# A change to a kernel

A Trainium2 kernel in raw Bass. Each change is traced through the code before it is run; then its result is given, and at the end why.

## The inputs

From the reference program:

~~~python
D_MODEL = 1024
BATCH = 1
SEQ = 256
DEPTH = 2
MEM_LEN = 256
XA_HEADS = 4
XA_HEAD_DIM = D_MODEL // XA_HEADS
D_FF = 256 * ((8 * D_MODEL // 3 + 255) // 256)
BRANCH_W = D_MODEL // 2
S5_GROUP = 16
S5_GROUPS = BRANCH_W // S5_GROUP
S5_STATE = 64
LRU_HEADS = 8
LRU_HEAD_DIM = BRANCH_W // LRU_HEADS
LRU_CONV = 4
LRU_C = 8.0
RW_HEAD_DIM = 64
RW_HEADS = BRANCH_W // RW_HEAD_DIM
RW_DECAY_RANK = 64
RW_A_RANK = 64
RW_GATE_RANK = 128
RW_COLS = 3 * BRANCH_W + RW_DECAY_RANK + RW_A_RANK + RW_GATE_RANK
N_BRANCH = 3
IN_COLS = BRANCH_W + 2 * BRANCH_W + RW_COLS + N_BRANCH * D_MODEL
IN_SPLITS = [BRANCH_W, 2 * BRANCH_W, 3 * BRANCH_W, 3 * BRANCH_W + RW_COLS]
RW_SPLITS = [BRANCH_W, 2 * BRANCH_W, 3 * BRANCH_W, 3 * BRANCH_W + RW_DECAY_RANK,
             3 * BRANCH_W + RW_DECAY_RANK + RW_A_RANK]
ALPHA = (2 * DEPTH) ** 0.25
BETA = (8 * DEPTH) ** -0.25
LN_EPS = 1e-5
RW_GN_EPS = 64e-5
kernel_name = "hybrid_s5_rglru_rwkv7_deepnorm_trunk"
~~~

The reference program's inputs, by name, type and shape:

~~~text
x: float32 [1, 256, 1024]
mem: float32 [1, 256, 1024]
ffn1_wg: float32 [2, 1024, 2816]
ffn1_wu: float32 [2, 1024, 2816]
ffn1_wd: float32 [2, 2816, 1024]
ln1_g: float32 [2, 1024]
ln1_b: float32 [2, 1024]
w_in: float32 [2, 1024, 6400]
s5_lam_re: float32 [2, 32, 64]
s5_lam_im: float32 [2, 32, 64]
s5_log_dt: float32 [2, 32]
s5_b_re: float32 [2, 32, 64, 16]
s5_b_im: float32 [2, 32, 64, 16]
s5_c_re: float32 [2, 32, 16, 64]
s5_c_im: float32 [2, 32, 16, 64]
s5_d: float32 [2, 512]
s5_glu_w1: float32 [2, 512, 1024]
s5_glu_w2: float32 [2, 512, 1024]
lru_conv_w: float32 [2, 4, 512]
lru_conv_b: float32 [2, 512]
lru_wa: float32 [2, 8, 64, 64]
lru_ba: float32 [2, 512]
lru_wx: float32 [2, 8, 64, 64]
lru_bx: float32 [2, 512]
lru_lambda: float32 [2, 512]
lru_w_out: float32 [2, 512, 1024]
rw_mu: float32 [2, 1792]
rw_w0: float32 [2, 512]
rw_w_up: float32 [2, 64, 512]
rw_a0: float32 [2, 512]
rw_a_up: float32 [2, 64, 512]
rw_g_up: float32 [2, 128, 512]
rw_k_k: float32 [2, 512]
rw_k_a: float32 [2, 512]
rw_r_k: float32 [2, 8, 64]
rw_ln_g: float32 [2, 512]
rw_ln_b: float32 [2, 512]
rw_w_out: float32 [2, 512, 1024]
mix_w_out: float32 [2, 1024, 1024]
ln2_g: float32 [2, 1024]
ln2_b: float32 [2, 1024]
xa_wq: float32 [2, 1024, 1024]
xa_wkv: float32 [2, 1024, 2048]
xa_wo: float32 [2, 1024, 1024]
ln3_g: float32 [2, 1024]
ln3_b: float32 [2, 1024]
ffn2_wg: float32 [2, 1024, 2816]
ffn2_wu: float32 [2, 1024, 2816]
ffn2_wd: float32 [2, 2816, 1024]
ln4_g: float32 [2, 1024]
ln4_b: float32 [2, 1024]
~~~

## The kernel

This version passes the check below. Parts that the changes do not touch are left out, as marked.

~~~python
from contextlib import ExitStack
import concourse.bass as bass
import numpy as np
from concourse import mybir
ALU = mybir.AluOpType
ACT = mybir.ActivationFunctionType
AX = mybir.AxisListType
F32 = mybir.dt.float32
F32R = mybir.dt.float32r
P = 128
D = 1024
T = 256
# ... lines 13 to 19 left out
NT = T // P
# ... lines 21 to 51 left out
    at, where = start, {}
# ... lines 53 to 107 left out
PIECES = [(kind, j, m) for kind, j in PLAN if kind not in NOT_WEIGHTS for m in range(2)]
# ... lines 109 to 122 left out
def trunk(nc, io, consts, out):
    with ExitStack() as ctx:
# ... lines 125 to 135 left out
        def sem(name, n=None):
            s = nc.alloc_semaphore(name)
            per_layer[s.name] = n
            return s
        def at(s, n):
            return s, layer[0] * per_layer[s.name] + n
# ... lines 142 to 178 left out
        xtok = view(xtok_t, 0, NT, D)
# ... lines 180 to 199 left out
        vm = view(reg_r, 6144, 2, D)
# ... lines 201 to 207 left out
        memtok = view(reg_z, LX_AT, 2, D)
# ... lines 209 to 232 left out
        lnbc = view(work, 0, 2, D)
# ... lines 234 to 248 left out
        col = {}
        used = [0]
        def small_cols(name, n):
# ... lines 252 to 258 stand in the diff
        rstd = [small_cols(f"rstd{t}", 1) for t in range(NT)]
        dt_, xr, rho, th, em, den = (small_cols(n, NS) for n in ("dt", "xr", "rho", "th", "em", "den"))
        ang, rnd, phi, s1, c1, aab = (small_cols(n, NS) for n in ("ang", "rnd", "phi", "s1", "c1", "aab"))
        nre, nim, fr, fi, t1, t2 = (small_cols(n, NS) for n in ("nre", "nim", "fr", "fi", "t1", "t2"))
        lbr, rho2, fr1, fi1 = (small_cols(n, NS) for n in ("lbr", "rho2", "fr1", "fi1"))
        dt_raw = small_cols("dt_raw", 2)
        u_, w_, w2_, pl = (small_cols(n, NW) for n in ("u", "w", "w2", "pl"))
        sp8, sp8n, omka, alam = (small_cols(n, NW) for n in ("sp8", "sp8n", "omka", "alam"))
        pC = small_cols("pC", NQ).rearrange("p (t c) -> p t c", t=NW)
        kkn = small_cols("kkn", 2 * NT * NW)
        nmax, rsum, rinv = (small_cols(n, 2 * XH) for n in ("nmax", "rsum", "rinv"))
        assert used[0] <= 512
        banks = [ctx.enter_context(nc.psum_tensor(f"bank{b}", [P, 512], F32)) for b in range(4)]
        upper = ctx.enter_context(nc.psum_tensor("banks4to7", [P, 2048], F32))
        banks += [upper[:, 512 * b:512 * b + 512] for b in range(4)]
# ... lines 274 to 279 left out
        def rota(kind, j, b=0):
# ... lines 281 to 292 left out
        s_piece = sem("piece_multiplied", len(PIECES))
# ... lines 294 to 311 left out
        s_lny = sem("ln_residual_read", 8)
        s_lnv = sem("ln_variance", 8)
        s_lnr = sem("ln_rstd", 8)
        s_lnb = sem("ln_bias", 4)
# ... lines 316 to 323 stand in the diff
        s_xg = sem("x_tok_gain_applied", 14)
        s_xgd = sem("x_tok_scaled_by_dve", 2)
        s_p1 = sem("prep_dve", 4)
        s_p2 = sem("prep_act", 6)
# ... lines 328 to 392 left out
        s_mean = sem("rwkv_mean", 1)
        s_yc = sem("rwkv_centred", 1)
        s_ysq = sem("rwkv_centred_squared", 1)
        s_var = sem("rwkv_variance", 1)
        s_gnr = sem("rwkv_std", 1)
        s_yrw = sem("rwkv_gated", 1)
# ... lines 399 to 405 stand in the diff
        s_kv = sem("memory_kv_evac", 8)
        s_memT = sem("memory_turned", 4)
        s_memTe = sem("memory_turned_evac", 4)
        s_q = sem("q_evac", 4)
# ... lines 410 to 457 left out
        def source(l, kind, j, m):
            def rows(w, k0, nk, c0, n):
                part = w[l, bass.ds(k0 * P, nk * P), bass.ds(c0, n)]
# ... lines 461 to 464 left out
            if kind in ("d0", "d1", "mix", "wo"):
                w = {"d0": "ffn1_wd", "d1": "ffn2_wd", "mix": "mix_w_out", "wo": "xa_wo"}[kind]
                return rows(io[w], j * 2 + m, 1, 0, D)
            if kind == "v":
                return rows(io["xa_wkv"], ND // 2 * m, ND // 2, D + 256 * j, 256)
            w, c0 = {"g0": ("ffn1_wg", 0), "u0": ("ffn1_wu", 0), "g1": ("ffn2_wg", 0), "u1": ("ffn2_wu", 0),
                     "z": ("w_in", 0), "gate": ("w_in", GATE0), "k": ("xa_wkv", 0),
                     "q": ("xa_wq", 0)}[kind]
            return rows(io[w], 0, ND, j * 256 + (c0 + P * m), P)
        def slot(ring, i, nk, cols):
            return ring[:, i * PIECE:i * PIECE + nk * cols].rearrange("p (k n) -> p k n", k=nk)
        def number(kind, j, m, l=None):
# ... lines 477 to 484 left out
            return ring_hi[:, (f % SPLIT) * PIECE:(f % SPLIT + 1) * PIECE]
        def split_index(kind, j, m=1, ahead=0, l=None, further=True):
            i = min(SPLIT_AT[number(kind, j, m, l)] + ahead, len(SPLITS) - 1)
# ... lines 488 to 493 stand in the diff
            eng.wait_ge(*at(s_piece, INDEX[(kind, j, 1)] + 1))
        class Steps:
            def __init__(self, eng, chain):
                self.eng, self.chain, self.n = eng, chain, {}
            def mark(self, ins, s):
                ins.then_inc(s, 1)
                self.n[s.name] = self.n.get(s.name, 0) + 1
                return self.n[s.name]
            def then(self, ins, s=None):
                s = s or self.chain
                self.eng.wait_ge(s, self.mark(ins, s))
        block = ctx.enter_context(nc.Block())
        @block.sync
        def _(sp):
            sp.dma_start(cst[:, 0:P], consts[:, 0:P]).then_inc(s_pre, 16)
            for t in range(NT):
                sp.dma_start(xtok[:, t, :], io["x"][0, t * P:(t + 1) * P, :]).then_inc(s_prex[t], 16)
            def parameters(l):
# ... lines 512 to 516 left out
                for name, (r0, n) in PCOL_A.items():
                    if name == "log_dt":
                        a = io["s5_log_dt"][l].rearrange("(s g) -> s g", g=2)
                        out.append((dt_raw[r0:r0 + n, :], a, s_par))
                        continue
# ... lines 522 to 524 left out
                    elif name == "conv_w":
# ... lines 526 to 533 left out
                for par in range(2):
                    for g, name in enumerate(("lru_wa", "lru_wx")):
                        out.append((view(wgate, 512 * g, NW, P)[C * par:C * par + C, :, C * par:C * par + C],
                                    io[name][l].rearrange("(t h) i j -> h i t j", h=2)[par], s_raw))
                for g, name in enumerate(("s5_b_re", "s5_b_im")):
# ... lines 539 to 541 left out
                for g, name in enumerate(("s5_c_re", "s5_c_im")):
# ... lines 543 to 547 left out
            def piece(l, n):
                kind, j, m = PIECES[n]
                n += l * len(PIECES)
                if n >= RAW:
                    sp.wait_ge(s_piece, n - RAW + 1)
                src, nk, cols = source(l, kind, j, m)
                sp.dma_start(slot(raw, n % RAW, nk, cols), src).then_inc(s_w[n % RAW], 16)
            for l in range(L):
                params = parameters(l)
                if l == 0:
# ... lines 558 to 562 left out
                    for n in range(RAW, len(PIECES)):
                        piece(0, n)
                        for dst, src, s in params[:13 if n < RAW + 2 else 4]:
                            sp.dma_start(dst, src).then_inc(s, 16)
                        del params[:13 if n < RAW + 2 else 4]
                else:
                    for n in range(len(PIECES)):
                        piece(l, n)
                        for dst, src, s in params[4 * n:4 * n + 4]:
                            sp.dma_start(dst, src).then_inc(s, 16)
            for t in range(NT):
                sp.wait_ge(s_last[t], 1)
                sp.dma_start(out[0, t * P:(t + 1) * P, :], xtok[:, t, :]).then_inc(s_out, 16)
            sp.wait_ge(s_out, 16 * NT)
        @block.tensor
        def _(pe):
            mm = nc.tensor.matmul
            def claim(kind, j, b=0):
# ... lines 581 to 583 left out
                elif layer[0]:
                    s, v = released(*max((x for x in ROTA if ROTA_AT[x] % 4 == r), key=ROTA_AT.get))
                    pe.wait_ge(*at(s, v - per_layer[s.name]))
                return banks[r % 4]
            def take(kind, j, m):
                n = number(kind, j, m)
                who, i = LO_AT[n]
# ... lines 591 to 599 stand in the diff
                    n = number(kind, j, m)
                    loaded(pe, n)
                    w, o = slot(raw, n % RAW, NW, 256), claim(kind, j, m)
                    for c in range(2):
                        for k in range(NW):
                            last = mm(o[:, c * T:(c + 1) * T], w[:, k, c * P:(c + 1) * P], src[:, k, :],
                                      start=(k == 0), stop=(k == NW - 1))
                elif kind in WIDE:
# ... lines 608 to 611 left out
                    for k in range(ND):
                        mm(both, hi[:, k, :], xT_both[:, :, k, :], start=(k == 0), stop=(k == ND - 1), skip_group_check=True)
                    lo = take(kind, j, m)[1]
                    for k in range(ND):
                        last = mm(o[:, 0:T], lo[:, k, :], src[0][:, k, :], start=False, stop=(k == ND - 1),
                                  skip_group_check=True)
                else:
# ... lines 619 to 622 left out
                    for i, k in enumerate(range(ND) if kind == "k" else (4, 5, 0, 1, 6, 7, 2, 3)):
                        if ready is not None and i % 2 == 0:
                            ready(k // 2)
                        last = mm3(o[:, m * T:(m + 1) * T], [x[:, k, :] for x in w], [x[:, k, :] for x in src],
                                   i == 0, i == ND - 1)
                last.then_inc(s_piece, 1)
            def first_chunk(kind, j, n):
                order, wide = (4, 5, 6, 7, 0, 1, 2, 3), kind in WIDE
                ws, os = [], []
                for m in range(2):
# ... lines 633 to 635 left out
                    ws.append(take(kind, j, m))
                    for i, k in enumerate(order):
                        if m == 0 and i % 2 == 0:
                            if n is None:
                                pe.wait_ge(s_preA if k < 4 else s_preD, k // 2 % 2 + 1)
                            elif k < 4:
# ... lines 642 to 644 left out
                        for w in ws[m]:
                            mm(os[m][0], w[:, k, :], xT[0][:, k, :], start=((wide or m == 0) and i == 0 and w is ws[m][0]),
                               stop=(wide and i == ND - 1 and w is ws[m][1]), skip_group_check=True)
                for m in range(2):
                    for i, k in enumerate(order):
                        if m == 0 and i % 2 == 0:
                            if n is None:
                                pe.wait_ge(s_preX, i // 2 + 1)
                            elif k < 4:
# ... lines 654 to 656 left out
                        last = mm(os[m][1], ws[m][0][:, k, :], xT[1][:, k, :], start=False,
                                  stop=(i == ND - 1), skip_group_check=True)
                    last.then_inc(s_piece, 1)
            def by_channel(kind, j, src, ready=None):
                half_chunk(kind, j, 0, src, ready)
                half_chunk(kind, j, 1, src)
            def token_piece(kind, j, m, src, first):
                w = take(kind, j, m)
# ... lines 665 to 671 stand in the diff
                    return token_last(kind, j, src)
                for m in range(2):
# ... lines 674 to 688 stand in the diff
                        if kind == "g0" and j == 0 and layer[0] == 0:
                            first_chunk(kind, j, None)
                            pe.wait_ge(s_cst, 16)
                        elif kind[0] == "g" and j == 0:
# ... lines 693 to 695 left out
                    elif kind == "cT":
                        turn_bc("cT", (0, 1))
                    elif kind == "rowsT":
# ... lines 699 to 704 left out
                    else:
                        if j == 0 and (i or layer[0]):
                            pe.wait_ge(*at(s_lny, 3 * NT * i))
                        pe.wait_ge(*at(s_hl, i * (NF // 2) + j + 1))
                        by_token(kind, j, hT, j == 0, j == NF // 2 - 1)
            def ln_turn(n, between=None):
                def turn(t, d):
# ... lines 712 to 727 stand in the diff
                for b in bs:
                    o, src = claim(kind, 0, b), (c_bd if kind == "cT" else b_bd)[b]
                    pe.wait_ge(*at(s_p3, b + 1 + (2 if kind == "bT" else 0)))
                    for t in range(NW):
                        last = nc.tensor.transpose(o[:, t * P:(t + 1) * P], src[:, t, :], ident)
                    last.then_inc(s_bcT, 1)
            def s5_k0():
                o = claim("k0", 0)
                for t in range(NW):
                    for i in range(2):
                        for q in range(4):
                            c = slice(32 * q, 32 * q + 32)
                            last = mm(o[c, 32 * t:32 * t + 32], b_bd[i][:, t, c], view(cT, 512 * i, NW, P)[:, t, c],
                                      start=(t == 0 and i == 0), stop=(i == 1), skip_group_check=True)
                last.then_inc(s_k0, 1)
            pe.wait_ge(s_pre, 16)
            for t in range(NT):
                pe.wait_ge(s_prex[t], 16)
                for b in (2, 3, 0, 1):
                    for d in (2 * b, 2 * b + 1):
                        last = nc.tensor.transpose(banks[4 + b][:, (d % 2) * T + t * P:(d % 2) * T + (t + 1) * P],
                                                   xtok[:, t, d * P:(d + 1) * P], ident)
                    if t == 1:
                        last.then_inc(s_preT, 1)
            for i in range(15):
                mm(banks[1][:, 0:P], ident, ident, start=True, stop=True)
            for l in range(L):
# ... lines 755 to 764 left out
                def s5_in(t):
                    if t == 0:
                        pe.wait_ge(*at(s_z, 2))
                        pe.wait_ge(*at(s_bce, 6))
                        pe.wait_ge(*at(s_lny, 2))
                    else:
                        pe.wait_ge(*at(s_fwd, 2 * t))
                    for i in range(2):
                        for j, w in enumerate((bT1, bT)):
                            for q in range(4):
                                r = slice(32 * q, 32 * q + 32)
                                last = mm(banks[4 + q][:, H * i:H * i + H], view(w, 512 * i, NW, P)[r, t, :],
# ... lines 777 to 779 left out
                def s5_out(t):
# ... lines 781 to 785 left out
                    def term(j, at_k, n, w, c, i, stop=False):
                        for q in range(4):
                            r = slice(32 * q, 32 * q + 32)
                            last = mm(o[r, j, at_k:at_k + n], w[:, t, r], s5n[t % 2][q % 2][:, c, q // 2, i, 0:n],
                                      start=False, stop=stop, skip_group_check=True)
                        return last
                    for q in range(4):
                        r = slice(32 * q, 32 * q + 32)
                        mm(o[r, 0, :], k0T[r, t, :], zu2[r, t, :, 0], start=True, stop=False, skip_group_check=True)
# ... lines 795 to 806 left out
                for step in (("in", 1), None, ("out", 0), ("in", 2), None, ("out", 1), ("in", 3), None, ("out", 2), None):
# ... lines 808 to 810 left out
                    if step is None:
                        continue
# ... lines 813 to 816 left out
                while zq:
                    if len(zq) == 1:
                        pe.wait_ge(*at(s_fwd, 8))
                        pe.wait_ge(*at(s_lora_in, 2))
                        for t in range(NW):
                            last = mm(bank(4 + t // 2, 2, T)[:, t % 2, :], ups[0:C, t * P:(t + 1) * P],
                                      lora_in[0:C, 0, :], start=True, stop=True)
                        last.then_inc(s_lora, 1)
                        for t in range(NW):
                            last = mm(bank(6 + t // 2, 2, T)[:, t % 2, :], ups[C:P, t * P:(t + 1) * P],
# ... lines 827 to 960 left out
                for i in range(5):
# ... lines 962 to 970 left out
                    kind, j, src = fill[i]
# ... lines 972 to 990 left out
                for c in range(NC):
# ... lines 992 to 1024 left out
                    for h in range(8):
# ... lines 1026 to 1029 left out
                        last = mm(o, SV[:, c, h, :], G[:, 2 * q + par, C:P], start=(t == 0), stop=(c == 0),
                                  skip_group_check=True)
# ... lines 1032 to 1047 left out
                for h in range(2):
                    last = mm(banks[4 + h][:, :], const("heads"), yT[:, 2 * h:2 * h + 2, :], start=True, stop=True)
                last.then_inc(s_mean, 1)
                def memory_values(j):
                    o = claim("v", j)
                    for m in range(2):
                        w = take("v", j, m)
                        for t in range(2):
                            for k in range(ND // 2):
                                last = mm3(o[:, t * 256:(t + 1) * 256],
                                           [x[:, ND // 2 * m + k, t * P:(t + 1) * P] for x in memT],
                                           [x[:, k, :] for x in w], m == 0 and t == 0 and k == 0,
                                           m == 1 and k == ND // 2 - 1, skip_group_check=True)
                        last.then_inc(s_piece, 1)
                by_channel("k", 0, memT, lambda b: pe.wait_ge(*at(s_memTl, b + 1)))
                pe.wait_ge(*at(s_ysq, 1))
                for h in range(2):
                    last = mm(banks[6 + h][:, :], const("heads"), wk[1][:, 2 * h:2 * h + 2, :], start=True, stop=True)
# ... lines 1066 to 1080 left out
                def scores(h):
# ... lines 1082 to 1085 left out
                    for t in range(NT):
                        for d in range(2):
                            last = mm(o[:, t * M:(t + 1) * M], qT[:, 2 * h + d, t * P:(t + 1) * P],
# ... lines 1089 to 1097 left out
                def values(h):
                    pe.wait_ge(*at(s_pTe, h + 1))
                    for d in range(2):
                        for m in range(2):
                            last = mm(banks[rota("attn", h)][:, d * T:(d + 1) * T], vm[:, m, (2 * h + d) * P:(2 * h + d + 1) * P],
# ... lines 1103 to 1136 left out
        def _(act):
            st = Steps(act, c_act)
            def f(o, i, func, **kw):
                return nc.scalar.activation(o, i, func, **kw)
            hi_at = [0]
            def hi_to(kind, j, m=1, ahead=0, l=None, further=True):
                while hi_at[0] <= split_index(kind, j, m, ahead, l, further):
                    i = hi_at[0]
                    if i >= SPLIT:
                        act.wait_ge(s_piece, SPLITS[i - SPLIT] + 1)
# ... lines 1147 to 1149 left out
            def normalise(n, t):
                if t == 1:
                    act.wait_ge(*at(s_lnc, n + 1))
                    act.wait_ge(*at(s_lnr, NT * n + 2))
                    x = xtok[:, 1, 0:512]
# ... lines 1155 to 1161 stand in the diff
                        ins = f(o[:, d, :], bank(4 + b, 2, T)[:, d % 2, :], ACT.Identity, scale=pc(f"ln{n}_g", d),
                                bias=pc(f"ln{n}_b", d))
                    return ins
                for b in range(2):
# ... lines 1166 to 1173 left out
            def hidden_hi(i, j):
                hi_to(f"u{i}", j, 1, ahead=2)
                act.wait_ge(*at(s_h, i * (NF // 2) + j + 1))
                if j >= HELD:
                    done_chunk(act, f"d{i}", j - HELD)
                at_j = held("d", j)
                st.mark(f(hT[0][:, at_j:at_j + 2, :].rearrange("p a t -> p (a t)"), htmp[j % 2], ACT.Copy), s_hh)
            def rotation(q, *piece):
                act.wait_ge(*at(s_rot, 4 * q + 1))
                sl = slice(8 * q, 8 * q + 8)
                st.mark(f(sinT[:, sl, :], rot[0], ACT.Sin, scale=float(np.pi)), s_rots)
                hi_to(*piece)
                act.wait_ge(*at(s_rot, 4 * q + 2))
                st.mark(f(cosT[:, sl, :], rot[1], ACT.Sin, scale=-float(np.pi), bias=HALF_PI), s_rots)
# ... lines 1188 to 1190 left out
            for l in range(L):
                layer[0] = l
                def prep1():
# ... lines 1194 to 1196 left out
                    st.mark(f(u_, alam, ACT.Exp, scale=-1.0), s_p2)
                def prep2():
                    act.wait_ge(*at(s_p1, 2))
                    st.mark(f(rho, xr, ACT.Exp), s_p2)
                    st.mark(f(th, xr, ACT.Tanh, scale=0.5), s_p2)
                def prep3():
                    act.wait_ge(*at(s_p1, 3))
                    st.mark(f(s1, ang, ACT.Sin, scale=0.5), s_p2)
                    st.mark(f(c1, aab, ACT.Sin, scale=-0.5, bias=HALF_PI), s_p2)
                def prep_evac(kind, bs):
                    for b in bs:
# ... lines 1208 to 1211 left out
                        else:
                            ins = f(view(cT, 512 * b, 512), o, ACT.Copy, scale=-1.0 if b else 1.0)
                            if b == 0:
                                ins = f(cN[0].rearrange("p t c -> p (t c)"), o, ACT.Copy, scale=-1.0)
# ... lines 1216 to 1225 left out
                def ln_weights(n):
# ... lines 1227 to 1231 left out
                    for k, x in enumerate("gb"):
                        act.dma_start(lnbc[:, k, :], io[f"ln{n + 1}_{x}"][l].unsqueeze(0).to_broadcast([P, D]))\
# ... lines 1234 to 1247 left out
                for j in ZORD:
                    hi_to("z", j, ahead=1)
                    done_chunk(act, "z", j)
# ... lines 1251 to 1262 left out
                for g in range(2):
                    act.wait_ge(*at(s_lora, g + 1))
                    for t in range(NW):
                        st.mark(f((sw, ra)[g][:, t, :], bank(4 + 2 * g + t // 2, 2, T)[:, t % 2, :], ACT.Sigmoid,
                                  bias=pc("a0" if g else "w0", t)), s_lora_a)
# ... lines 1268 to 1293 left out
                def glu_sigmoid(j):
                    for b in range(2):
                        act.wait_ge(*at(s_piece, INDEX[("w2", j, b)] + 1))
# ... lines 1297 to 1307 left out
                for g in range(2):
                    act.wait_ge(*at(s_lg, g + 1))
                    for t in range(NW):
                        st.mark(f((a_, gi_)[g][:, t, :], bank(4 + 2 * g + t // 2, 2, T)[:, t % 2, :], ACT.Sigmoid,
                                  bias=pc("bx" if g else "ba", t)), s_lga)
# ... lines 1313 to 1375 left out
                for h in range(2):
                    ins = f(wk[2][:, 2 * h:2 * h + 2, :], bank(6 + h, 2, T), ACT.Sqrt, bias=GNE, scale=1.0 / C)
# ... lines 1378 to 1405 left out
                def softmax_exp(h):
                    act.wait_ge(*at(s_mx, h + 1))
                    for t in range(NT):
                        k = NT * h + t
                        ins = f(attn_p[:, h, t, :], banks[rota("attn", h)][:, t * M:(t + 1) * M], ACT.Exp, bias=nmax[:, k:k + 1],
                                scale=1.0 / 16.0, accum_out=rsum[:, k:k + 1])
                    st.mark(ins, s_ex2)
                def q_evac(j):
                    done_chunk(act, "q", j)
# ... lines 1415 to 1467 left out
        def _(dve):
            st = Steps(dve, c_dve)
            v = nc.vector
            tt, ts, stt = v.tensor_tensor, v.tensor_scalar, v.scalar_tensor_tensor
            lo_at = [0]
            def lo_to(kind, j, m=1, ahead=0, l=None, further=True):
                while lo_at[0] <= split_index(kind, j, m, ahead, l, further):
                    i = lo_at[0]
                    if LO_AT[SPLITS[i]][0] == "dve":
                        dve.wait_ge(s_hi, i + 1)
                        n = SPLITS[i]
                        st.mark(tt(lo_flat(n), raw_flat(n), hi_flat(i), ALU.subtract), s_lo["dve"])
                    lo_at[0] += 1
# ... lines 1481 to 1499 stand in the diff
                        for piece in halfway:
                            lo_to(*piece, further=False)
                if not (n == 3 and layer[0] == L - 1):
                    x = xtok[:, 1, 0:512]
                    st.mark(ts(x, x, mv[1][:, 0:1], None, ALU.subtract), s_lnc)
                for piece in within:
                    lo_to(*piece, further=False)
                dve.wait_ge(*at(s_lnr, NT * n + NT))
# ... lines 1508 to 1515 stand in the diff
                                 ALU.mult, ALU.add)
                    return ins
                for piece in between:
# ... lines 1519 to 1524 left out
                for b in range(2, 4):
                    sl = slice(2 * b, 2 * b + 2)
                    st.then(affine(xf, b))
                    st.mark(tt(xT[1][:, sl, :], xf[:, sl, :], xT[0][:, sl, :], ALU.subtract), s_xTd)
            def add_halves(kind, j, m, o):
                dve.wait_ge(*at(s_piece, INDEX[(kind, j, m)] + 1))
# ... lines 1531 to 1559 left out
            for b in (2, 3, 0, 1):
# ... lines 1561 to 1565 left out
                tt(xT[1][:, sl, :], bank(4 + b, 2, T), xT[0][:, sl, :], ALU.subtract).then_inc(s_preX, 1)
            def prep():
# ... lines 1568 to 1572 left out
                st.then(stt(alam, lam, -1.0, lam, ALU.mult, ALU.max), s_p1)
            def angle_reduced():
# ... lines 1575 to 1578 left out
                st.then(ts(rnd, ang, 1.0 / TWO_PI, MAGIC, ALU.mult, ALU.add))
                st.then(ts(rnd, rnd, MAGIC, None, ALU.subtract))
            def angle_parts():
                for part in (PI_A, PI_B, PI_C):
                    st.then(stt(ang, rnd, -part, ang, ALU.mult, ALU.add))
                st.then(stt(aab, ang, -1.0, ang, ALU.mult, ALU.max), s_p1)
                st.then(ts(phi, ang, 2.0 / TWO_PI, None, ALU.mult))
            def softplus_argument():
                dve.wait_ge(*at(s_p2, 2))
                st.then(ts(w_, u_, 2.0, None, ALU.add))
# ... lines 1589 to 1591 left out
                st.then(ts(pl, w2_, 1.0 / 19.0, None, ALU.mult))
            def softplus_series(first, end):
                for k in range(first, end, -2):
                    st.then(stt(pl, pl, 1.0 / k, w2_, ALU.add, ALU.mult))
            def softplus_result():
                lam = pc("lam", 0, NW)
                st.then(stt(pl, pl, 1.0, w_, ALU.add, ALU.mult))
                st.then(ts(u_, lam, -1.0, 0.0, ALU.mult, ALU.max))
                st.then(stt(pl, pl, 2.0, u_, ALU.mult, ALU.add))
                v.tensor_scalar(sp8, pl, 8.0, None, ALU.mult)
                v.tensor_scalar(sp8n, pl, -8.0, None, ALU.mult)
                st.then(ts(omka, pc("k_a", 0, NW), -1.0, 1.0, ALU.mult, ALU.add))
            def pole_less_one():
                dve.wait_ge(*at(s_p2, 6))
                st.then(stt(em, rho, 1.0, th, ALU.add, ALU.mult))
                st.then(tt(t1, s1, s1, ALU.mult))
                st.then(ts(t2, t1, -2.0, 1.0, ALU.mult, ALU.add))
                st.then(tt(t2, em, t2, ALU.mult))
                st.then(stt(nre, t1, -2.0, t2, ALU.mult, ALU.add))
            def pole_imaginary():
                st.then(stt(t1, s1, 2.0, c1, ALU.mult, ALU.mult))
                st.then(tt(nim, rho, t1, ALU.mult))
                st.then(ts(lbr, nre, 1.0, None, ALU.add))
# ... lines 1615 to 1710 left out
            for l in range(L):
# ... lines 1712 to 1716 left out
                def s5_half(t, b, piece):
                    sl = slice(4 * t + b, 4 * t + b + 3, 2)
                    cs, sn = (x[:, sl, :].unsqueeze(2).to_broadcast([P, 2, 2, H]) for x in (cosT, sinT))
                    src = upper[:, :].rearrange("p (h b c) -> p h b c", h=2, b=2)[:, :, b, 0:T]\
# ... lines 1721 to 1842 left out
                def merge(k):
# ... lines 1844 to 1855 left out
                    done_chunk(dve, kind, j)
# ... lines 1857 to 1881 left out
                st.then(stt(th_, h_, 1.0, th_, ALU.add, ALU.mult), s_lq)
# ... lines 1883 to 1887 left out
                def masked(name, par):
                    m = const(name)[C * par:C * par + C]
                    return upper[C * par:C * par + C, 1024 - 1024 * par:2048 - 1024 * par]\
# ... lines 1891 to 1941 left out
                for c in range(NC):
# ... lines 1943 to 1947 left out
                    if c < NC - 1:
                        dve.wait_ge(*at(s_Sn, c + 1))
                        pcb = pC[:, :, c:c + 1].to_broadcast([P, NW, C])
                        src, new = bank(7, 2, NW, C)[:, 0], S0[(c + 1) % 2]
                        if c:
                            st.then(tt(new, src, S0[c % 2], ALU.add))
                            st.then(tt(new, new, pcb, ALU.mult), s_S)
                        else:
# ... lines 1956 to 1962 stand in the diff
                    sl = slice(2 * b, 2 * b + 2)
                    st.mark(tt(memT[1][:, sl, :], bank(rota("memT", 0, b), 2, M), memT[0][:, sl, :], ALU.subtract),
# ... lines 1965 to 1970 stand in the diff
                st.then(ins, s_yc)
                lo_to("k", 1)
                dve.wait_ge(*at(s_gnr, 1))
                for h in range(2):
# ... lines 1975 to 1977 left out
                for t in range(NW):
                    ins = ts(yc[:, t, :], yc[:, t, :], pc("gn_g", t), pc("gn_b", t), ALU.mult, ALU.add)
# ... lines 1980 to 1985 left out
                def merged_lo(j):
                    dve.wait_ge(*at(s_mh, j + 1))
                    sl = slice(2 * j, 2 * j + 2)
                    st.mark(tt(merged_r[1][:, sl, :], merged[:, sl, :], merged_r[0][:, sl, :], ALU.subtract), s_ml)
# ... lines 1990 to 2004 left out
                def score_max(h):
# ... lines 2006 to 2008 left out
                    st.then(ts(nmax[:, k], nmax[:, k], -1.0 / 16.0, None, ALU.mult), s_mx)
                def normalise(h):
# ... lines 2011 to 2013 left out
                    for t in range(NT):
                        ins = ts(attn_p[:, h, t, :], attn_p[:, h, t, :], rinv[:, NT * h + t:NT * h + t + 1], None,
                                 ALU.mult)
                    st.then(ins, s_pn)
                def o_evac(h):
# ... lines 2019 to 2021 left out
                    st.mark(tt(oT[1][:, sl, :], bank(rota("attn", h), 2, T), oT[0][:, sl, :], ALU.subtract), s_oe)
# ... lines 2023 to 2049 left out
            st.then(tt(xtok[:, 1, :], xtok[:, 1, :], lnbc[:, 0, :], ALU.mult))
            tt(xtok[:, 1, :], xtok[:, 1, :], lnbc[:, 1, :], ALU.add).then_inc(s_last[1], 1)
        @block.gpsimd
        def _(pool):
# ... lines 2054 to 2058 left out
            def ln(n, first=None):
                final = n == 3 and layer[0] == L - 1
                if first:
                    piece_lo(*first)
                for t in range(NT):
                    pool.wait_ge(*at(s_lnv, NT * n + t + 1))
                    st.then(tt(rstd[t], vare[t], NEG_HALF, ALU.pow), s_lnr)
                    if t == 0:
# ... lines 2067 to 2073 stand in the diff
                for b in range(2):
                    pool.wait_ge(*at(s_xTa, 2 * n + b + 1))
                    sl = slice(2 * b, 2 * b + 2)
                    st.mark(tt(xT[1][:, sl, :], xf[:, sl, :], xT[0][:, sl, :], ALU.subtract), s_xTp)
                pool.wait_ge(*at(s_xTd, 2 * n + 2))
                pool.wait_ge(*at(s_lnT, 5 * n + 5))
                for t in range(NT if n else 1):
                    st.then(tt(xtok[:, t, :], xtok[:, t, :], lnbc[:, 0, :], ALU.mult), s_xg)
                    st.then(tt(xtok[:, t, :], xtok[:, t, :], lnbc[:, 1, :], ALU.add), s_xg)
            def piece_lo(kind, j, m, l=None):
# ... lines 2084 to 2086 left out
                st.then(tt(lo_flat(n), raw_flat(n), hi_flat(i), ALU.subtract), s_lo["pool"])
            def hidden_lo(i, j):
                pool.wait_ge(*at(s_hh, i * (NF // 2) + j + 1))
                at_j = held("d", j)
                hi, lo = (x[:, at_j:at_j + 2, :].rearrange("p a t -> p (a t)") for x in hT)
                st.mark(tt(lo, htmp[j % 2], hi, ALU.subtract), s_hl)
            piece_lo("g0", 0, 0, 0)
            for l in range(L):
# ... lines 2095 to 2113 left out
                for i in range(4):
# ... lines 2115 to 2117 left out
                    st.then(tt(bt_tmp[0], bt_tmp[0], bt_tmp[1], ALU.add if i % 2 else ALU.subtract))
# ... lines 2119 to 2134 left out
                st.then(tt(o_im, c_tmp[0], c_tmp[1], ALU.subtract), s_c1)
# ... lines 2136 to 2154 left out
def kernel(**inputs):
# ... lines 2156 to 2166 left out
    out = nc.dram_tensor("out_0_dram", (1, T, D), F32, kind="ExternalOutput").ap()
# ... lines 2168 to 2170 left out
~~~

## The check

Each version is built for the chip and then run in the instruction-level simulator with its race detector on. The run must end, and the outputs must be finite and agree with the reference within bounds. A version can fail by a data race, a semaphore race, a deadlock, NaN or inf, wrong values, a read of memory that it has not written, or a refusal by the build. The simulator fills memory that was never written with NaN and refuses most reads of bytes that still belong to an earlier tile.

## Change 1, to the kernel above

~~~diff
--- before.py
+++ after.py
@@ -252,7 +252,7 @@
             col[name] = small[:, used[0]:used[0] + n]
             used[0] += n
             return col[name]
-        stats = [small_cols(f"stats{t}", 12) for t in range(NT)]
+        stats = [small_cols(f"stats{t}", 12 + 12 * t) for t in range(NT)]
         mv = [small_cols(f"mv{t}", 2) for t in range(NT)]
         vare = [small_cols(f"vare{t}", 1) for t in range(NT)]
         nbias = [small_cols(f"nbias{t}", 1) for t in range(NT)]
@@ -316,8 +316,8 @@
         s_lnc = sem("ln_second_tile_centred", 4)
         s_xha = sem("xT_hi_from_act", 8)
         s_xhd = sem("xT_hi_from_dve", 8)
-        s_lnx = sem("ln_normalised_dve", 4)
-        s_lnxa = sem("ln_normalised_act", 8)
+        s_lnx = sem("ln_normalised_dve", 8)
+        s_lnxa = sem("ln_normalised_act", 12)
         s_lnT = sem("ln_turned", 20)
         s_xTa = sem("xT_from_act", 8)
         s_xTd = sem("xT_from_dve", 8)
@@ -399,7 +399,7 @@
         s_gact = sem("gates_activated", 12)
         s_glu = sem("glu_sigmoid", 4)
         s_m = sem("merged_banks_read", 12)
-        s_acc = sem("token_banks_multiplied", 12)
+        s_acc = sem("token_columns_multiplied", 16)
         s_bonr = sem("rwkv_bonus_read", 1)
         s_dtx = sem("log_dt_rows_spread", 1)
         s_zz = sem("row_zeros_written", 2)
@@ -488,6 +488,7 @@
             if further and i + 1 < len(SPLITS) and SPLITS[i + 1] == SPLITS[i] + 1:
                 i += 1
             return i
+        LAST_COLUMNS = ((0, 0, 512), (0, 512, 512), (1, 0, 512), (1, 512, 256), (1, 768, 256))
         def held(kind, j):
             return 2 * (j % HELD) if kind[0] == "d" else 2 * j
         def done_chunk(eng, kind, j):
@@ -591,9 +592,9 @@
                 pe.wait_ge(s_lo[who], i + 1)
                 _, nk, cols = source(0, kind, j, m)
                 return [slot(ring_hi, SPLIT_AT[n] % SPLIT, nk, cols), slot(ring_lo, n % RAW, nk, cols)]
-            def mm3(o, a, b, first, last, **kw):
-                mm(o, a[0], b[0], start=first, stop=False, **kw)
-                mm(o, a[0], b[1], start=False, stop=False, **kw)
+            def mm3(o, a, b, first, last, closed=False, **kw):
+                mm(o, a[0], b[0], start=first, stop=closed, **kw)
+                mm(o, a[0], b[1], start=False, stop=closed, **kw)
                 return mm(o, a[1], b[0], start=False, stop=last, **kw)
             def half_chunk(kind, j, m, src, ready=None):
                 if kind in PLAIN:
@@ -665,7 +666,8 @@
                 for t in range(NT):
                     for h in range(2):
                         last = mm3(banks[4 + 2 * t + h][:, :], [x[:, held(kind, j) + m, t * P:(t + 1) * P] for x in src],
-                                   [x[:, 0, 512 * h:512 * (h + 1)] for x in w], first and m == 0, False)
+                                   [x[:, 0, 512 * h:512 * (h + 1)] for x in w], first and m == 0, True, True,
+                                   skip_group_check=True)
                 last.then_inc(s_piece, 1)
             def by_token(kind, j, src, first, last_chunk):
                 if last_chunk:
@@ -674,15 +676,15 @@
                     token_piece(kind, j, m, src, first)
             def token_last(kind, j, src):
                 ws = [take(kind, j, m) for m in range(2)]
-                for t in range(NT):
-                    for h in range(2):
-                        for m, w in enumerate(ws):
-                            last = mm3(banks[4 + 2 * t + h][:, :], [x[:, held(kind, j) + m, t * P:(t + 1) * P] for x in src],
-                                       [x[:, 0, 512 * h:512 * (h + 1)] for x in w], False, m == 1)
-                            if t == 1 and h == 1:
-                                last.then_inc(s_piece, 1)
-                            elif m == 1:
-                                last.then_inc(s_acc, 1)
+                for t, c0, n in LAST_COLUMNS:
+                    for m, w in enumerate(ws):
+                        last = mm3(upper[:, 1024 * t + c0:1024 * t + c0 + n],
+                                   [x[:, held(kind, j) + m, t * P:(t + 1) * P] for x in src],
+                                   [x[:, 0, c0:c0 + n] for x in w], False, True, True, skip_group_check=True)
+                        if (t, c0, n) == LAST_COLUMNS[-1]:
+                            last.then_inc(s_piece, 1)
+                        elif m == 1:
+                            last.then_inc(s_acc, 1)
             def ffn(i):
                 for kind, j in ffn_items(i):
                     if kind[0] in "gu":
@@ -712,16 +714,18 @@
                     return nc.tensor.transpose(banks[4 + d // 2][:, (d % 2) * T + t * P:(d % 2) * T + (t + 1) * P],
                                                xtok[:, t, d * P:(d + 1) * P], ident)
                 pe.wait_ge(*at(s_lny, NT * n + NT))
-                pe.wait_ge(*at(s_lnxa, NT * n + 1))
                 for d in range(ND):
+                    if d % 4 == 0:
+                        pe.wait_ge(*at(s_lnxa, 3 * n + d // 4 + 1))
                     last = turn(0, d)
                 last.then_inc(s_lnT, 1)
                 if between:
                     between()
-                pe.wait_ge(*at(s_lnx, n + 1))
                 for b in (2, 3, 0, 1):
+                    if b >= 2:
+                        pe.wait_ge(*at(s_lnx, 2 * n + b - 1))
                     if b == 0:
-                        pe.wait_ge(*at(s_lnxa, NT * n + 2))
+                        pe.wait_ge(*at(s_lnxa, 3 * n + 3))
                     turn(1, 2 * b)
                     turn(1, 2 * b + 1).then_inc(s_lnT, 1)
             def turn_bc(kind, bs):
@@ -1155,7 +1159,9 @@
                     st.mark(f(x, x, ACT.Copy, scale=rstd[1]), s_lnxa)
                     return
                 act.wait_ge(*at(s_lnb, n + 1))
-                st.mark(f(xtok[:, 0, :], xtok[:, 0, :], ACT.Identity, scale=rstd[0], bias=nbias[0]), s_lnxa)
+                for h in range(2):
+                    x = xtok[:, 0, 512 * h:512 * h + 512]
+                    st.mark(f(x, x, ACT.Identity, scale=rstd[0], bias=nbias[0]), s_lnxa)
             def ln(n):
                 def affine(o, b):
                     for d in (2 * b, 2 * b + 1):
@@ -1481,19 +1487,24 @@
             def ln(n, kind, j, scale, after, within=(), between=(), halfway=()):
                 if n or layer[0]:
                     dve.wait_ge(*at(s_xg, max(4 * n - 2, 0)))
-                for t in range(NT):
-                    for h in range(2):
-                        if t == 0 or h == 0:
-                            dve.wait_ge(*at(s_acc, 3 * n + 2 * t + h + 1))
-                        else:
-                            done_chunk(dve, kind, j)
-                        x = xtok[:, t, 512 * h:512 * h + 512]
-                        ins = stt(x, banks[4 + 2 * t + h][:, :], scale, x, ALU.mult, ALU.add)
-                        if h == 1:
-                            st.then(ins, s_lny)
-                        else:
-                            st.then(ins)
-                        st.then(v.bn_stats(stats[t][:, 6 * h:6 * h + 6], x))
+                for i, (t, c0, width) in enumerate(LAST_COLUMNS):
+                    if i < len(LAST_COLUMNS) - 1:
+                        dve.wait_ge(*at(s_acc, 4 * n + i + 1))
+                    else:
+                        done_chunk(dve, kind, j)
+                    x = xtok[:, t, c0:c0 + width]
+                    ins = stt(x, upper[:, 1024 * t + c0:1024 * t + c0 + width], scale, x, ALU.mult, ALU.add)
+                    if c0 + width == D:
+                        st.then(ins, s_lny)
+                    else:
+                        st.then(ins)
+                    group = 256 if t else 512
+                    for c in range(c0, c0 + width, group):
+                        at_c = 6 * (c // group)
+                        ins = v.bn_stats(stats[t][:, at_c:at_c + 6], xtok[:, t, c:c + group])
+                    st.then(ins)
+                    if c0 + width < D:
+                        continue
                     st.then(v.bn_aggr(mv[t], stats[t]))
                     st.mark(ts(vare[t], mv[t][:, 1:2], LNE, None, ALU.add), s_lnv)
                     if t == 0:
@@ -1508,8 +1519,9 @@
                 if n == 3 and layer[0] == L - 1:
                     st.then(ts(xtok[:, 1, :], xtok[:, 1, :], mv[1][:, 0:1], rstd[1], ALU.subtract, ALU.mult))
                     return
-                x = xtok[:, 1, 512:D]
-                st.mark(ts(x, x, mv[1][:, 0:1], rstd[1], ALU.subtract, ALU.mult), s_lnx)
+                for h in range(2):
+                    x = xtok[:, 1, 512 + 256 * h:768 + 256 * h]
+                    st.mark(ts(x, x, mv[1][:, 0:1], rstd[1], ALU.subtract, ALU.mult), s_lnx)
                 def affine(o, b):
                     for d in (2 * b, 2 * b + 1):
                         ins = ts(o[:, d, :], bank(4 + b, 2, T)[:, d % 2, :], pc(f"ln{n}_g", d), pc(f"ln{n}_b", d),
@@ -1956,7 +1968,6 @@
                             st.then(tt(new, src, pcb, ALU.mult), s_S)
                         lo_to("gate", 9 + c, 0, further=False)
                 lo_to("k", 0)
-                dve.wait_ge(*at(s_mean, 1))
                 yc, sd = wk[0], wk[2]
                 def mem_lo(b):
                     dve.wait_ge(*at(s_memTe, b + 1))
@@ -1965,6 +1976,7 @@
                             s_memTl)
                 for b in range(4):
                     mem_lo(b)
+                dve.wait_ge(*at(s_mean, 1))
                 for h in range(2):
                     ins = stt(yc[:, 2 * h:2 * h + 2, :], bank(4 + h, 2, T), -1.0 / C, yT[:, 2 * h:2 * h + 2, :],
                               ALU.mult, ALU.add)
@@ -2067,7 +2079,7 @@
                         st.mark(g.tensor_scalar(nbias[0], mv[0][:, 0:1], rstd[0], -1.0, ALU.mult, ALU.mult), s_lnb)
                 pool.wait_ge(*at(s_lnw, 32 * (n + 1)))
                 if final:
-                    pool.wait_ge(*at(s_lnxa, NT * n + 1))
+                    pool.wait_ge(*at(s_lnxa, 3 * n + 2))
                     st.then(tt(xtok[:, 0, :], xtok[:, 0, :], lnbc[:, 0, :], ALU.mult))
                     tt(xtok[:, 0, :], xtok[:, 0, :], lnbc[:, 1, :], ALU.add).then_inc(s_last[0], 1)
                     return
~~~

### Trace

1. Hunks in order.
 - `stats`: tile 1 grows from 12 to 24 columns of `small`.
 - Semaphores: `s_lnx` 4→8, `s_lnxa` 8→12, `s_acc` 12→16 per layer.
 - `LAST_COLUMNS`: five (t, c0, n) entries.
 - `mm3`: a `closed` argument that sets `stop`.
 - `token_piece` closes every matmul.
 - `token_last` walks `LAST_COLUMNS` over `upper` (banks 4 to 7).
 - `ln_turn`: finer waits on `s_lnxa` and `s_lnx`.
 - ACT `normalise`: tile 0 in two halves.
 - DVE `ln`: five column groups, and bn_stats by 256 for tile 1.
 - DVE second-half normalise in two 256-column parts.
 - The `s_mean` wait moves below the `mem_lo` loop.
 - Pool's final wait becomes `3 * n + 2`.

2. Space in `small`. The growth is 12 fp32 columns against `assert used[0] <= 512`. NS, NQ and NC are defined in lines left out. With NS=16, NW=4 and NQ=16, the sizes the slices suggest, the total is 34 + 352 + 2 + 32 + 16 + 16 + 24 = 476 before, 488 after. The assert holds on that reading.

3. bn_stats fields. Tile 0, group 512: c=0 gives at_c 0, and c=512 gives 6; 12 columns are filled. Tile 1, group 256: entry (1,0,512) gives c=0 and 256, at_c 0 and 6; entry (1,512,256) gives 12; entry (1,768,256) gives 18. All 24 columns are written before `bn_aggr(mv[t], stats[t])`. The groups within a tile are equal, so mean and variance stay right. Does the first bn_stats of the pair need its own mark? The second is marked by `st.then(ins)` and follows it on VectorE, whose queue the Trainium skill calls strict FIFO; the aggregate waits for that mark. The columns are disjoint, so this closes.

4. `s_acc` counts. `token_last` increments at m == 1 for four entries and gives `s_piece` at the last entry, on both m. `s_piece` thus rises by two at the fifth, as `INDEX[(kind, j, 1)] + 1` requires. DVE waits 4n+1 to 4n+4 and then `done_chunk`. For n=0 the values are 1 to 4, for n=3 they are 13 to 16, matching the constant 16. Only PE increments in the printed lines.

5. `s_lny`: DVE marks where `c0 + width == D`, which is (0,512,512) and (1,768,256). That is two per ln, so `NT * n + NT` is met. The `continue` skips the aggregate for the other three entries, and `halfway` still runs once, after tile 0.

6. `s_lnxa`. ACT marks two halves for t=0 and one for t=1, three per n. PE waits 3n+1 before d=0, 3n+2 before d=4, and 3n+3 before b=0. Columns 0:512 are d=0..3, so each wait covers its read. Could t=1 be marked first? The removed wait `NT * n + 1` for tile 0 and `NT * n + 2` for tile 1 shows that order. For the final LN, ACT gives 9+2=11 by tile 0, and Pool waits `3 * n + 2` = 11. Closed.

7. `s_lnx`. The DVE parts are 512:768 and 768:1024. PE at b=2 turns d=4,5 (512:768) after 2n+1, and at b=3 turns d=6,7 after 2n+2. The last n=3 gives 8. The final LN of the last layer skips the marks, and nothing later reads them.

8. Moved `s_mean` wait. `mem_lo` reads `bank(rota("memT", 0, b))` and waits on `s_memTe`. ROTA banks are `banks[r % 4]`, whereas `s_mean` guards banks 4 and 5. The `stt` that reads banks 4 and 5 still follows the wait. PE increments `s_mean` before the `k` pieces that need `s_memTl`, so no new cycle appears.

9. Accumulation flags. `token_piece` starts with `first and m == 0`, one start per bank. The later matmuls have start False and `stop` True. The skill says `last_mm` has no effect on the bits, so sums continue after a closed matmul. The 256-wide final matmuls add onto set bits in columns of bank 7. Values stay right, and nothing in the arithmetic is lost.

10. PSUM addresses in `token_last`. Entry (0,0,512) is upper 0:512, bank 4; (0,512,512) is bank 5; (1,0,512) is upper 1024:1536, bank 6. Entry (1,512,256) is upper 1536:1792 and (1,768,256) is upper 1792:2048. Both lie in bank 7, all 128 partitions.

11. What orders the fourth entry's reader against the fifth entry's writer? PE runs `last.then_inc(s_acc, 1)` after the fourth entry, giving 4n+4, then at once issues six matmuls into bank 7 columns 256:512. PE has no wait there. DVE passes `dve.wait_ge(*at(s_acc, 4 * n + i + 1))` with i=3 and runs `stt(x, upper[:, 1536:1792], ...)`, a read of bank 7. DVE's wait on `s_piece` comes only with i=4. So a PE write and a DVE read of bank 7, in the same quadrants, are unordered. The old code released one whole bank at a time and waited with `done_chunk` for the last.

12. Does the disjointness of the columns help? By the skill, any TensorE write with a VectorE access in one bank and quadrant at once raises `PSUM_COLLISION`, disjoint columns included, and the guard must go by bank and quadrant. `skip_group_check` removes only a group check, not this. Could DVE's lag keep them apart? DVE has a `stt` and a bn_stats per earlier entry, plus tile 0's statistics and any `halfway` splits, so it may arrive after PE has finished. That is timing, not order; no printed semaphore secures it.

13. Weighing. Counts, statistics, transposes and the moved wait close. The only open fault is bank 7 between the fourth and fifth entries, at the first ln of layer 0 and at every later one. It is unordered on every schedule, though overlap in time depends on DVE's lag. If the detector judges order by bank, the forecast is a PSUM bank conflict; if by bytes or by actual overlap, the version could run through with right values.

Verdict before the run: it fails with a data race (chance of passing: 42 in 100).

### Result

The version failed with a data race.

~~~text
PsumBankConflict: PSUM bank conflict (core 0): DVE READ(banks4to7) and the earlier PE WRITE(banks4to7) both use PSUM bank 7, partitions 0-31, and nothing orders them: the earlier instruction is PE instruction #1031 and engine DVE is only synchronized with PE instructions through #1025.
Prior Instruction I-2318 :  PE Matmult out=[dt.float32@banks4to7_set+1792:[[2048, 128], [1, 256]]] in=[dt.float32r@ring_hi_51_set+2816:[[3072, 128], [1, 256]], dt.float32r@hT_lo_66_set+1408:[[2048, 128], [1, 128]]] start_tensor_calc=False stop_tensor_calc=True tile_size=(128, 128) tile_position=(0, 0)  update:S[piece_multiplied]++1
Current Instruction I-15825 : DVE TensorScalarPtr wait:S[token_columns_multiplied]>=4 out=[dt.float32@x_tok_52_set+1536:[[2048, 128], [1, 256]]] in=[dt.float32@banks4to7_set+1536:[[2048, 128], [1, 256]], 0.35355339059327373, dt.float32@x_tok_52_set+1536:[[2048, 128], [1, 256]]] op0=AluOpType.mult reverse0=False op1=AluOpType.add reverse1=False apply_transpose=False is_tensor_scalar_addr=False is_scalar_tensor_tensor=True is_tensor_tensor_scan=False negate_second_output=False  update:S[dve_chain]++1
~~~

## Trying a fix

Step 11 found it. DVE's `TensorScalarPtr` waits for `token_columns_multiplied` >= 4, which reaches PE #1025. Six matmuls, #1026 to #1031, then write columns 1792:2048 of bank 7 beside the read at 1536. Both bank 7 reads need the final `s_piece`; other entries fill whole banks.

~~~diff
--- before.py
+++ after.py
@@ -1489,5 +1489,5 @@
                     dve.wait_ge(*at(s_xg, max(4 * n - 2, 0)))
                 for i, (t, c0, width) in enumerate(LAST_COLUMNS):
-                    if i < len(LAST_COLUMNS) - 1:
+                    if i < len(LAST_COLUMNS) - 2:
                         dve.wait_ge(*at(s_acc, 4 * n + i + 1))
                     else:
~~~

Entries three and four, counted from zero, now both wait in `done_chunk`, so every PE write to bank 7 precedes either read. PE still raises `s_acc` four times per ln, so 4n+1 to 4n+3 and 16 per layer hold; the fourth increment follows the counted ones on PE. No cycle arises, since PE needs no DVE step between the entries. The moved `s_mean` wait may hide an aliasing race on memT, whose placement is left out. Chance of passing: 80 in 100.

The patched version passed the check.

The patched version passed, but was not run on a chip. The patch cures the fault: both reads of bank 7 now wait in `done_chunk`, for every ln, since all share the loop. It gives up the early read of columns 512:768 of tile 1; the finer statistics and normalising stay. The fourth `s_acc` increment now releases nothing by itself. The aliasing race on memT that the forecast guessed at, from left-out lines, did not show.

## Why change 1 failed

The rule is in the message and in the Trainium skill's PSUM page: between two different engines, order in PSUM goes by bank and 32-partition quadrant, not by bytes, so disjoint columns do not help. Before the change each (t, h) filled a whole bank, and `done_chunk` guarded the last one.

On a chip the same pair raises `PSUM_COLLISION` and corrupts the read if the two overlap in time. Whether DVE's lag would keep them apart is not run.

The trace in hindsight. The forecast was right. Step 11 decided it, and step 12 gave the bank and quadrant rule; both hold. The doubt left in step 13, "if by bytes or by actual overlap", is settled: the checker objects by bank, for lack of order, over disjoint columns. Step 2 guessed NS, NW and NQ; its 476 and 488 add up on those guesses. Step 6 on the ACT order of tiles and step 8 on the `rota` banks leaned on left-out lines. The failing run stopped in the first ln and did not test those closings. The patched version keeps the hunks of steps 6 to 8 and passed with them together, though none was run alone.

To carry over. When a change splits a PSUM bank's columns into separately released parts, check that no TensorE write to the same bank and quadrant can follow the release that a VectorE or ScalarE access waits on without itself waiting for that access; disjoint columns give no protection.
